# Attention score bank layout and sink staging in the sliding-window block, plus tile sequencing in the conformer convolution block

A Trainium2 kernel in raw Bass, reviewed for correctness before it was run.

## The reference

~~~python
import math
import jax, jax.numpy as jnp
from jax import lax
import numpy as np
D_MODEL = 1024
BATCH = 1
SEQ = 512
DEPTH = 2
N_A_LAYERS = DEPTH // 2
N_B_LAYERS = DEPTH - N_A_LAYERS
EPS = 1e-6
A_HEADS = 8
A_DK = 128
A_DV = 256
A_QK_W = A_HEADS * A_DK
A_V_W = A_HEADS * A_DV
A_CONV_CH = 2 * A_QK_W + A_V_W
A_IN_W = A_CONV_CH + A_V_W + 2 * A_HEADS
CONV_W = 4
CHUNK = 64
B_Q_HEADS = 32
B_KV_HEADS = 4
B_GROUP = B_Q_HEADS // B_KV_HEADS
B_HD = 64
B_W = B_Q_HEADS * B_HD
B_KV_W = B_KV_HEADS * B_HD
WINDOW = 128
BLOCK = 128
N_BUCKETS = 32
MAX_DIST = 128
def rms_norm(x, g):
    xf = x.astype(jnp.float32)
    y = xf * lax.rsqrt(jnp.mean(xf * xf, axis=-1, keepdims=True) + EPS)
    return (y * g.astype(jnp.float32)).astype(x.dtype)
def l2_norm(x):
    xf = x.astype(jnp.float32)
    return xf * lax.rsqrt(jnp.sum(xf * xf, axis=-1, keepdims=True) + EPS)
def causal_depthwise_conv(x, w):
    c = x.shape[-1]
    return lax.conv_general_dilated(
        x, w[:, None, :].astype(x.dtype), window_strides=(1,),
        padding=[(CONV_W - 1, 0)], dimension_numbers=("NWC", "WIO", "NWC"),
        feature_group_count=c)
def chunk_gated_delta_rule(q, k, v, g, beta):
    B, T, H, _ = q.shape
    N = T // CHUNK
    def chunks(t):
        return t.reshape(B, N, CHUNK, H, -1).transpose(0, 1, 3, 2, 4)
    q, k, v = chunks(q), chunks(k), chunks(v)
    g = jnp.cumsum(g.reshape(B, N, CHUNK, H).transpose(0, 1, 3, 2), axis=-1)
    beta = beta.reshape(B, N, CHUNK, H).transpose(0, 1, 3, 2)
    tri = jnp.tril(jnp.ones((CHUNK, CHUNK), dtype=bool))
    strict = jnp.tril(jnp.ones((CHUNK, CHUNK), dtype=bool), -1)
    decay = jnp.exp(jnp.where(tri, g[..., :, None] - g[..., None, :], -jnp.inf))
    kk = jnp.einsum("bnhcd,bnhsd->bnhcs", k, k)
    lower = jnp.where(strict, beta[..., :, None] * kk * decay, 0.0)
    rhs = jnp.concatenate([v * beta[..., None], k * (beta * jnp.exp(g))[..., None]], axis=-1)
    sol = lax.linalg.triangular_solve(lower, rhs, left_side=True, lower=True, unit_diagonal=True)
    u, w = sol[..., :A_DV], sol[..., A_DV:]
    qk = jnp.einsum("bnhcd,bnhsd->bnhcs", q, k) * decay
    q_dec = q * jnp.exp(g)[..., None]
    k_dec = k * jnp.exp(g[..., -1:] - g)[..., None]
    g_last = jnp.exp(g[..., -1])
    def step(S, inp):
        qk_i, qd_i, kd_i, u_i, w_i, gl_i = inp
        v_new = u_i - jnp.einsum("bhck,bhkv->bhcv", w_i, S)
        o = jnp.einsum("bhck,bhkv->bhcv", qd_i, S) + jnp.einsum("bhcs,bhsv->bhcv", qk_i, v_new)
        S = S * gl_i[..., None, None] + jnp.einsum("bhck,bhcv->bhkv", kd_i, v_new)
        return S, o
    xs = tuple(t.swapaxes(0, 1) for t in (qk, q_dec, k_dec, u, w, g_last))
    S0 = jnp.zeros((B, H, A_DK, A_DV), jnp.float32)
    _, o = lax.scan(step, S0, xs)
    return o.transpose(1, 0, 3, 2, 4).reshape(B, T, H, A_DV)
def gated_deltanet_mixer(h, w_in, conv_w, a_log, dt_bias, o_gain, w_out):
    B, T, _ = h.shape
    proj = h @ w_in
    qkv, z, ab = jnp.split(proj, [A_CONV_CH, A_CONV_CH + A_V_W], axis=-1)
    qkv = jax.nn.silu(causal_depthwise_conv(qkv, conv_w))
    q, k, v = jnp.split(qkv, [A_QK_W, 2 * A_QK_W], axis=-1)
    q = l2_norm(q.reshape(B, T, A_HEADS, A_DK)) * (A_DK ** -0.5)
    k = l2_norm(k.reshape(B, T, A_HEADS, A_DK))
    v = v.reshape(B, T, A_HEADS, A_DV).astype(jnp.float32)
    b_logit, a_logit = jnp.split(ab.astype(jnp.float32), 2, axis=-1)
    beta = jax.nn.sigmoid(b_logit)
    g = -jnp.exp(a_log.astype(jnp.float32)) * jax.nn.softplus(a_logit + dt_bias.astype(jnp.float32))
    o = chunk_gated_delta_rule(q, k, v, g, beta)
    o = rms_norm(o, o_gain) * jax.nn.silu(z.reshape(B, T, A_HEADS, A_DV).astype(jnp.float32))
    return o.reshape(B, T, A_V_W).astype(h.dtype) @ w_out
def shared_kv(x, kv_norm, w_kv, k_gain):
    B, T, _ = x.shape
    nb = T // BLOCK
    kv = rms_norm(x, kv_norm) @ w_kv
    k, v = jnp.split(kv, 2, axis=-1)
    k = rms_norm(k.reshape(B, T, B_KV_HEADS, B_HD), k_gain)
    v = v.reshape(B, T, B_KV_HEADS, B_HD)
    def band(t):
        tb = t.reshape(B, nb, BLOCK, B_KV_HEADS, B_HD)
        prev = jnp.concatenate([jnp.zeros_like(tb[:, :1]), tb[:, :-1]], axis=1)
        return jnp.concatenate([prev, tb], axis=2)
    return band(k), band(v)
def t5_causal_bucket(dist):
    n = np.maximum(dist, 0)
    max_exact = N_BUCKETS // 2
    large = max_exact + (np.log(np.maximum(n, 1) / max_exact) / np.log(MAX_DIST / max_exact)
                         * (N_BUCKETS - max_exact)).astype(np.int64)
    large = np.minimum(large, N_BUCKETS - 1)
    return np.where(n < max_exact, n, large).astype(np.int32)
def band_bias_and_mask(rel_bias, seq):
    nb = seq // BLOCK
    qi = np.arange(BLOCK)[:, None]
    s = np.arange(2 * BLOCK)[None, :]
    dist = qi + BLOCK - s
    in_window = (dist >= 0) & (dist < WINDOW)
    bias = rel_bias.astype(jnp.float32)[jnp.asarray(t5_causal_bucket(dist))]
    bias = bias.transpose(2, 0, 1).reshape(B_KV_HEADS, B_GROUP, BLOCK, 2 * BLOCK)
    key_pos = np.arange(nb)[:, None] * BLOCK - BLOCK + s
    mask = in_window[None] & (key_pos >= 0)[:, None, :]
    return bias, jnp.asarray(mask)
def swa_sink_mixer(h, w_in, q_gain, sinks, w_out, k_band, v_band, bias, mask):
    B, T, _ = h.shape
    nb = T // BLOCK
    q, z = jnp.split(h @ w_in, 2, axis=-1)
    q = rms_norm(q.reshape(B, T, B_Q_HEADS, B_HD), q_gain) * (B_HD ** -0.5)
    q = q.reshape(B, nb, BLOCK, B_KV_HEADS, B_GROUP, B_HD)
    logits = jnp.einsum("bnqkgd,bnskd->bnkgqs", q, k_band).astype(jnp.float32) + bias
    logits = jnp.where(mask[None, :, None, None], logits, -jnp.inf)
    sink = sinks.astype(jnp.float32).reshape(B_KV_HEADS, B_GROUP)[..., None, None]
    m = jnp.maximum(jnp.max(logits, axis=-1, keepdims=True), sink)
    p = jnp.exp(logits - m)
    probs = p / (jnp.sum(p, axis=-1, keepdims=True) + jnp.exp(sink - m))
    o = jnp.einsum("bnkgqs,bnskd->bnqkgd", probs.astype(v_band.dtype), v_band)
    o = o.reshape(B, T, B_W) * jax.nn.silu(z)
    return o @ w_out
def first_inputs(seed: int = 0) -> dict:
    key = jax.random.key(seed)
    ks = jax.random.split(key, 20)
    f = jnp.float32
    D = D_MODEL
    nA, nB = N_A_LAYERS, N_B_LAYERS
    def nrm(k, shape, scale):
        return jax.random.normal(k, shape, f) * scale
    dt = jnp.exp(jax.random.uniform(ks[5], (nA, A_HEADS), f, math.log(1e-3), math.log(1e-1)))
    return {
        "x": nrm(ks[0], (BATCH, SEQ, D), 1.0),
        "a_norm": 1.0 + nrm(ks[1], (nA, D), 0.02),
        "a_w_in": nrm(ks[2], (nA, D, A_IN_W), D ** -0.5),
        "a_conv": nrm(ks[3], (nA, CONV_W, A_CONV_CH), CONV_W ** -0.5),
        "a_A_log": jnp.log(jax.random.uniform(ks[4], (nA, A_HEADS), f, 1.0, 16.0)),
        "a_dt_bias": dt + jnp.log(-jnp.expm1(-dt)),
        "a_o_gain": 1.0 + nrm(ks[6], (nA, A_DV), 0.02),
        "a_w_out": nrm(ks[7], (nA, A_V_W, D), A_V_W ** -0.5),
        "kv_norm": 1.0 + nrm(ks[8], (D,), 0.02),
        "w_kv": nrm(ks[9], (D, 2 * B_KV_W), D ** -0.5),
        "k_gain": 1.0 + nrm(ks[10], (B_HD,), 0.02),
        "rel_bias": nrm(ks[11], (N_BUCKETS, B_Q_HEADS), 0.5),
        "b_norm": 1.0 + nrm(ks[12], (nB, D), 0.02),
        "b_w_in": nrm(ks[13], (nB, D, 2 * B_W), D ** -0.5),
        "b_q_gain": 1.0 + nrm(ks[14], (nB, B_HD), 0.02),
        "b_sinks": nrm(ks[15], (nB, B_Q_HEADS), 0.5),
        "b_w_out": nrm(ks[16], (nB, B_W, D), B_W ** -0.5),
    }
def first_block(x, a_norm, a_w_in, a_conv, a_A_log, a_dt_bias, a_o_gain, a_w_out,
              kv_norm, w_kv, k_gain, rel_bias,
              b_norm, b_w_in, b_q_gain, b_sinks, b_w_out):
    bias, mask = band_bias_and_mask(rel_bias, x.shape[1])
    k_band = v_band = None
    for layer in range(DEPTH):
        if layer < N_A_LAYERS:
            i = layer
            x = x + gated_deltanet_mixer(rms_norm(x, a_norm[i]), a_w_in[i], a_conv[i], a_A_log[i],
                                         a_dt_bias[i], a_o_gain[i], a_w_out[i])
            if layer == N_A_LAYERS - 1:
                k_band, v_band = shared_kv(x, kv_norm, w_kv, k_gain)
        else:
            j = layer - N_A_LAYERS
            x = x + swa_sink_mixer(rms_norm(x, b_norm[j]), b_w_in[j], b_q_gain[j], b_sinks[j],
                                   b_w_out[j], k_band, v_band, bias, mask)
    return x
N_MIXERS = 2
POOL_WINDOWS = (2, 4, 8, 16)
N_POOL_GROUPS = len(POOL_WINDOWS)
POOL_GROUP_DIM = D_MODEL // N_POOL_GROUPS
CONV_KERNEL = 31
D_FF = ((8 * D_MODEL // 3 + 255) // 256) * 256
RMS_EPS = 1e-6
LN_EPS = 1e-5
FFN_RESIDUAL_WEIGHT = 0.5
N_POOL_LAYERS = len(range(0, DEPTH, N_MIXERS))
N_CONV_LAYERS = len(range(1, DEPTH, N_MIXERS))
def rmsnorm(x, g):
    xf = x.astype(jnp.float32)
    y = xf * lax.rsqrt(jnp.mean(xf * xf, axis=-1, keepdims=True) + RMS_EPS)
    return (y * g.astype(jnp.float32)).astype(x.dtype)
def layernorm(x, g, b):
    xf = x.astype(jnp.float32)
    mu = jnp.mean(xf, axis=-1, keepdims=True)
    xc = xf - mu
    var = jnp.mean(xc * xc, axis=-1, keepdims=True)
    y = xc * lax.rsqrt(var + LN_EPS) * g.astype(jnp.float32) + b.astype(jnp.float32)
    return y.astype(x.dtype)
def swiglu_ffn(x, w_in, w_out):
    gate, up = jnp.split(x @ w_in, 2, axis=-1)
    return (jax.nn.silu(gate) * up) @ w_out
def pool_mixer(x, w_pool, b_pool, scale):
    B, S, D = x.shape
    xf = x.astype(jnp.float32)
    c = jnp.concatenate([jnp.zeros((B, 1, D), jnp.float32), jnp.cumsum(xf, axis=1)], axis=1)
    t = jnp.arange(S)
    parts = []
    for g, w in enumerate(POOL_WINDOWS):
        cg = c[..., g * POOL_GROUP_DIM:(g + 1) * POOL_GROUP_DIM]
        lo = jnp.clip(t - w // 2, 0, S)
        hi = jnp.clip(t - w // 2 + w, 0, S)
        cnt = (hi - lo).astype(jnp.float32)
        win_sum = jnp.take(cg, hi, axis=1) - jnp.take(cg, lo, axis=1)
        parts.append(win_sum / cnt[None, :, None])
    pooled = jnp.concatenate(parts, axis=-1) - xf
    pooled = pooled.astype(x.dtype).reshape(B, S, N_POOL_GROUPS, POOL_GROUP_DIM)
    y = jnp.einsum('bsgc,gcd->bsgd', pooled, w_pool).reshape(B, S, D) + b_pool
    return y * scale
def conformer_conv(x, w_pw1, b_pw1, w_dw, b_dw, ln_g, ln_b, w_pw2, b_pw2):
    D = x.shape[-1]
    a, gate = jnp.split(x @ w_pw1 + b_pw1, 2, axis=-1)
    h = a * jax.nn.sigmoid(gate)
    h = lax.conv_general_dilated(
        h, w_dw[:, None, :], window_strides=(1,),
        padding=[(CONV_KERNEL // 2, CONV_KERNEL // 2)],
        dimension_numbers=('NWC', 'WIO', 'NWC'),
        feature_group_count=D) + b_dw
    h = jax.nn.silu(layernorm(h, ln_g, ln_b))
    return h @ w_pw2 + b_pw2
def second_inputs(seed: int = 0) -> dict:
    key = jax.random.key(seed)
    ks = jax.random.split(key, 16)
    D, F, K = D_MODEL, D_FF, CONV_KERNEL
    nrm = lambda k, shape, s: jax.random.normal(k, shape, jnp.float32) * s
    return {
        "x": nrm(ks[0], (BATCH, SEQ, D), 1.0),
        "norm_g": 1.0 + nrm(ks[1], (DEPTH, 3, D), 0.05),
        "ffn_w_in": nrm(ks[2], (DEPTH, 2, D, 2 * F), D ** -0.5),
        "ffn_w_out": nrm(ks[3], (DEPTH, 2, F, D), F ** -0.5),
        "pool_w": nrm(ks[4], (N_POOL_LAYERS, N_POOL_GROUPS, POOL_GROUP_DIM, POOL_GROUP_DIM), POOL_GROUP_DIM ** -0.5),
        "pool_b": nrm(ks[5], (N_POOL_LAYERS, D), 0.02),
        "pool_scale": 1.0 + nrm(ks[6], (N_POOL_LAYERS, D), 0.1),
        "conv_w_pw1": nrm(ks[7], (N_CONV_LAYERS, D, 2 * D), D ** -0.5),
        "conv_b_pw1": nrm(ks[8], (N_CONV_LAYERS, 2 * D), 0.02),
        "conv_w_dw": nrm(ks[9], (N_CONV_LAYERS, K, D), K ** -0.5),
        "conv_b_dw": nrm(ks[10], (N_CONV_LAYERS, D), 0.02),
        "conv_ln_g": 1.0 + nrm(ks[11], (N_CONV_LAYERS, D), 0.05),
        "conv_ln_b": nrm(ks[12], (N_CONV_LAYERS, D), 0.02),
        "conv_w_pw2": nrm(ks[13], (N_CONV_LAYERS, D, D), D ** -0.5),
        "conv_b_pw2": nrm(ks[14], (N_CONV_LAYERS, D), 0.02),
        "final_g": 1.0 + nrm(ks[15], (D,), 0.05),
    }
def second_block(x, norm_g, ffn_w_in, ffn_w_out, pool_w, pool_b, pool_scale,
              conv_w_pw1, conv_b_pw1, conv_w_dw, conv_b_dw, conv_ln_g, conv_ln_b,
              conv_w_pw2, conv_b_pw2, final_g):
    for i in range(DEPTH):
        x = x + FFN_RESIDUAL_WEIGHT * swiglu_ffn(rmsnorm(x, norm_g[i, 0]), ffn_w_in[i, 0], ffn_w_out[i, 0])
        h = rmsnorm(x, norm_g[i, 1])
        j = i // N_MIXERS
        if i % N_MIXERS == 0:
            x = x + pool_mixer(h, pool_w[j], pool_b[j], pool_scale[j])
        else:
            x = x + conformer_conv(h, conv_w_pw1[j], conv_b_pw1[j], conv_w_dw[j], conv_b_dw[j],
                                   conv_ln_g[j], conv_ln_b[j], conv_w_pw2[j], conv_b_pw2[j])
        x = x + FFN_RESIDUAL_WEIGHT * swiglu_ffn(rmsnorm(x, norm_g[i, 2]), ffn_w_in[i, 1], ffn_w_out[i, 1])
    return rmsnorm(x, final_g)
def setup_inputs(seed=0):
    out = dict(first_inputs(seed))
    for name, value in second_inputs(seed + 1).items():
        if name != "x":
            out[name + "_2"] = value
    return out
def reference(
    x, a_norm, a_w_in, a_conv, a_A_log, a_dt_bias, a_o_gain, a_w_out, kv_norm, w_kv, k_gain,
    rel_bias, b_norm, b_w_in, b_q_gain, b_sinks, b_w_out, norm_g_2, ffn_w_in_2, ffn_w_out_2,
    pool_w_2, pool_b_2, pool_scale_2, conv_w_pw1_2, conv_b_pw1_2, conv_w_dw_2, conv_b_dw_2,
    conv_ln_g_2, conv_ln_b_2, conv_w_pw2_2, conv_b_pw2_2, final_g_2,
):
    x = first_block(
        x, a_norm, a_w_in, a_conv, a_A_log, a_dt_bias, a_o_gain, a_w_out, kv_norm, w_kv, k_gain,
        rel_bias, b_norm, b_w_in, b_q_gain, b_sinks, b_w_out,
    )
    return second_block(
        x, norm_g_2, ffn_w_in_2, ffn_w_out_2, pool_w_2, pool_b_2, pool_scale_2, conv_w_pw1_2,
        conv_b_pw1_2, conv_w_dw_2, conv_b_dw_2, conv_ln_g_2, conv_ln_b_2, conv_w_pw2_2,
        conv_b_pw2_2, final_g_2,
    )
_drawn_inputs = setup_inputs
def setup_inputs(seed=0):
    import zlib
    import numpy as np
    out = dict(_drawn_inputs(seed))
    spreads = {}
    factors = {'a_norm': 2.756,
     'a_o_gain': 4.891,
     'kv_norm': 8.0,
     'k_gain': 8.0,
     'b_norm': 8.0,
     'b_q_gain': 8.0,
     'b_sinks': 64.0,
     'pool_b_2': 200.0,
     'conv_b_pw1_2': 200.0,
     'conv_b_dw_2': 200.0,
     'conv_ln_b_2': 200.0,
     'conv_b_pw2_2': 200.0,
     'norm_g_2': 8.0,
     'ffn_w_in_2': 4.272,
     'ffn_w_out_2': 4.262,
     'pool_w_2': 2.956,
     'pool_scale_2': 32.184,
     'conv_w_pw1_2': 35.339,
     'conv_w_dw_2': 35.662,
     'conv_ln_g_2': 64.0,
     'conv_w_pw2_2': 26.998}
    for name, (base, spread) in spreads.items():
        noise = np.random.default_rng([zlib.crc32(name.encode()), seed]).standard_normal(out[name].shape)
        drawn = base * np.exp(spread * noise) if base else spread * noise
        out[name] = __import__('jax').numpy.asarray(drawn.astype(out[name].dtype))
    for name, factor in factors.items():
        out[name] = (out[name] * factor).astype(out[name].dtype)
    return out
~~~

## The kernel before

This version failed with a data race:

~~~text
PsumBankConflict: PSUM bank conflict (core 0): PE WRITE(ps) and the earlier PE WRITE(ps) both use PSUM bank 0, partitions 0-31, and nothing orders them: the earlier instruction is PE instruction #3196 and engine PE is only synchronized with PE instructions through #3195. PSUM collision: two Tensor Engine matmuls from different row tiles (stationary operands at SBUF partitions 0 and 64, tiling mode 64x128) write the same PSUM bank quadrant (partitions 0-127 and 0-127) without ordering. The PE array runs different row tiles of one tiling mode concurrently; on trn2 this is NRT error 1004 (PSUM_COLLISION) at 4 or more fp32 columns per matmul and silently wrong sums at 1-2 columns. Order the two with a semaphore wait, or put them on different banks. (neuron-cc's scheduler fences such pairs, in a pass concourse does not run; Tile serializes the accesses to each PSUM bank.)
Prior Instruction I-8115 :  PE Matmult wait:S[in_free]>=R[PE_tmp_8112] out=[dt.float32@ps_set:[[4096, 128], [1, 128]]] in=[dt.float32@k_cur_set+384:[[512, 64], [1, 128]], dt.float32@q_cur_set:[[1024, 64], [1, 128]]] start_tensor_calc=True stop_tensor_calc=True tile_size=(64, 128) tile_position=(0, 0) 
Current Instruction I-8116 :  PE Matmult out=[dt.float32@ps_set+256:[[4096, 128], [1, 128]]] in=[dt.float32@k_cur_set+33152:[[512, 64], [1, 128]], dt.float32@q_cur_set+65536:[[1024, 64], [1, 128]]] start_tensor_calc=True stop_tensor_calc=True tile_size=(64, 128) tile_position=(64, 0) 
~~~

Parts that the change does not touch are left out, as marked.

~~~python
import math
from contextlib import ExitStack
import numpy as np
import concourse.bass as bass
from concourse import mybir
F32 = mybir.dt.float32
F32R = mybir.dt.float32r
ACT = mybir.ActivationFunctionType
ALU = mybir.AluOpType
P = 128
D = 1024
T = 512
KC = D // P
TC = T // P
A_HEADS, A_DK, A_DV, TAPS = 8, 128, 256, 4
A_QK_W, A_V_W = A_HEADS * A_DK, A_HEADS * A_DV
A_Z0 = 2 * A_QK_W + A_V_W
A_AB0 = A_Z0 + A_V_W
A_PAIRS = A_HEADS // 2
B_HEADS, B_KV, B_HD = 32, 4, 64
B_W, B_KV_W = B_HEADS * B_HD, B_KV * B_HD
WINDOW = 128
BUCKETS, MAX_DIST = 32, 128
FF = 2816
FF_STEPS = FF // 256
DW = 31
DW_PAD = DW // 2
POOL_PAD = 8
LEVELS = 7
TILE = 2048
MASKED = -1e30
EPS, LN_EPS = 1e-6, 1e-5
A_BODY = "IIIIIIOO"
B_BODY = "IIO"
FF_TILES = "II" + "IIO" * (FF_STEPS - 1) + "O"
TILES = A_BODY * A_PAIRS + "II" + B_BODY * 8
T_KV = len(A_BODY) * A_PAIRS
T_B = T_KV + 2
T_FF = [len(TILES)]
TILES += FF_TILES
T_POOL = len(TILES)
# ... lines 42 to 52 left out
CHUNKS = {"I": 2, "O": 8, "P": 8}
CHUNK_CREDIT, SPLIT_CREDIT, IN_CREDIT, OUT_CREDIT = 1, 2, 4, 8
# ... lines 55 to 86 left out
DW_ROWS = DW * KC
PARAMS = {}
# ... lines 89 to 102 left out
def build(nc, x, a_norm, a_w_in, a_conv, a_A_log, a_dt_bias, a_o_gain, a_w_out, kv_norm, w_kv,
# ... lines 104 to 107 left out
    with ctx:
        def sb(name, shape, dt=F32, into=ctx):
            return into.enter_context(nc.sbuf_tensor(name, shape, dt))
        def sem(name):
            return ctx.enter_context(nc.semaphore(name))
# ... lines 113 to 137 left out
        NORM_COLS = 7 * T
# ... lines 139 to 151 left out
        with ExitStack() as s:
# ... lines 153 to 161 left out
            decay = sb("decay", [P, 2, T], into=s)
            expg = sb("expg", [P, 2, T], into=s)
            lower_T = sb("lower_T", [P, 2, T], into=s)
            qk_T = sb("qk_T", [P, 2, T], into=s)
            k_dec = sb("k_dec", [P, 2, T], into=s)
            v_beta = sb("v_beta", [P, 2, TC, A_DV], into=s)
            v_new = sb("v_new", [P, 2, A_DV], into=s)
            state = sb("state", [P, 2, A_DV], into=s)
            z_gate = sb("z_gate", [P, 2, T], into=s)
        inv_T, inv, prod, neg_wT, k_bg = g_wide, b_wide, masked, decay, expg
        o_out = v_beta[:].rearrange("p a c v -> p (a c v)").rearrange("p (n t) -> p n t", t=T)
        with ExitStack() as s:
            sb("below_b", [P, NORM_COLS], into=s)
            k_rev = sb("k_rev", [P, B_KV, T], into=s)
            v_rev = sb("v_rev", [P, TC, B_KV, B_HD], into=s)
            k_cur = sb("k_cur", [P, T], into=s)
            v_cur = sb("v_cur", [P, TC, 3 * B_HD], into=s)
            bias_cur = sb("bias_cur", [P, 2, 4, 2 * P], into=s)
            small = {k: sb("row_" + k, [P, 2, 4], into=s) for k in ("max", "top", "neg", "sinkd", "sinke", "sum", "den", "inv")}
            with ExitStack() as s2:
                kvf = sb("kvf", [P, 4, T], into=s2)
                kv_sq = sb("kv_sq", [P, 2, T], into=s2)
                k_tok = sb("k_tok", [P, TC, B_KV, 2, B_HD], into=s2)
                v_tok = sb("v_tok", [P, TC, B_KV_W], into=s2)
            q_cur = sb("q_cur", [P, 2, T], into=s)
            q_sq = sb("q_sq", [P, 2, T], into=s)
            zb_gate = sb("zb_gate", [P, 2, T], into=s)
            probs = sb("probs", [P, 2, 4, 2 * P], into=s)
            probs_T = sb("probs_T", [P, 2, 2, 4, P], into=s)
        with ExitStack() as s:
            sb("below_c", [P, NORM_COLS], into=s)
            f_gate = sb("f_gate", [P, 2, T], into=s)
            f_hid = sb("f_hid", [P, 2, T], into=s)
            pool_h = sb("pool_h", [P, KC, T + 2 * POOL_PAD], into=s)
            pool_s = sb("pool_s", [P, 2, T + 2 * POOL_PAD], into=s)
            inv_cnt = sb("inv_cnt", [P, 4, T], into=s)
            pool_y = sb("pool_y", [P, 2, T], into=s)
        with ExitStack() as s:
            sb("below_d", [P, NORM_COLS], into=s)
            glu = sb("glu", [P, KC, T + 2 * DW_PAD], into=s)
            glu_s = sb("glu_s", [P, 2, T], into=s)
            dw_y = sb("dw_y", [P, KC, T], into=s)
            ln_mean = sb("ln_mean", [P, T], into=s)
            y_tok = sb("y_tok", [P, TC, D], into=s)
        rel_scratch = nc.dram_tensor("rel_scratch", [B_HEADS, 3 * P], F32, kind="Internal").ap()
        rel_band = bass.AP(tensor=rel_scratch.tensor, offset=0, ap=[[3 * P, B_HEADS], [1, P], [1, 2 * P]])
        ps = ctx.enter_context(nc.psum_tensor("ps", [P, 8, T], F32))
# ... lines 209 to 227 left out
        SMALL = 16 * 5
# ... lines 229 to 237 left out
        def load(sp, t, src, i=None, period=0):
# ... lines 239 to 241 left out
            sp.dma_start(dst, src).then_inc(raw_loaded[t % 2], 16)
        def round_tile(act, t, i=None, period=0):
            act.wait_ge(raw_loaded[t % 2], at(lambda u: 16 * (u // 2 + 1), t, i, period))
            if t >= 2 or i is not None:
                act.wait_ge(chunk_done, at(lambda u: chunks_before(u - 1) + CHUNK_CREDIT, t, i, period))
            nc.scalar.activation(w_hi[:, t % 2], w_raw[:, t % 2], ACT.Copy).then_inc(hi_done, 1)
        def split_tile(dve, t, i=None, period=0):
            dve.wait_ge(hi_done, at(lambda u: u + 1, t, i, period))
            nc.vector.tensor_tensor(w_lo[:, t % 2], w_raw[:, t % 2], w_hi[:, t % 2].bitcast(F32),
                                    ALU.subtract).then_inc(lo_done, 1)
        def products(dst, terms, arrives=None):
            for k, (wh, wl, xh, xl) in enumerate(terms):
# ... lines 254 to 259 left out
            return m
        def pe_tile(pe, t, i=None, period=0, h_from=None, all_free=False):
            kind, slot = TILES[t], t % 2
            pe.wait_ge(lo_done, at(lambda u: u + 1 + SPLIT_CREDIT, t, i, period))
            wh, wl = w_hi[:, slot], w_lo[:, slot]
            if kind == "I":
                bank = 2 * ((in_before(t) // 2) % 2)
                pe.wait_ge(in_free, at(in_before, t, i, period) + (IN_CREDIT if all_free else IN_CREDIT - 2))
                for c in range(2):
                    terms = []
# ... lines 270 to 356 left out
        def dve_h(dve, m, q, gain, prev_tile=None):
# ... lines 358 to 360 left out
            for n in range(KC + 1):
# ... lines 362 to 366 left out
                if n >= 1:
                    dve.wait_ge(h_hi_ready, 8 * q + n)
                    nc.vector.tensor_tensor(h_lo[:, n - 1], n_h[:, (n - 1) % 2],
                                            h_hi[:, n - 1].bitcast(F32), ALU.subtract).then_inc(h_ready, 1)
        def act_h(act, q):
            for n in range(KC):
                act.wait_ge(hf_ready, 8 * q + n + 1)
                nc.scalar.activation(h_hi[:, n], n_h[:, n % 2], ACT.Copy).then_inc(h_hi_ready, 1)
        NA = len(A_BODY)
# ... lines 376 to 423 left out
        def act_gates(act):
# ... lines 425 to 435 left out
            gates_act.done("alog", nc.scalar.activation(a_neg[:], a_log[:], ACT.Exp))
            gates_dve.wait(act, "neg")
            cum = ps[:, 6, 0:32].rearrange("p (c h) -> p c h", h=8)
            tot = ps[:, 6, 32:64].rearrange("p (c h) -> p c h", h=8)
# ... lines 440 to 676 left out
        def pair_wait(eng, t, i=None, period=0):
            eng.wait_ge(pair_ready, at(lambda u: pairs_before(u) + 1, t, i, period))
        def dve_pair(dve, t, src, i=None, period=0):
            buf = pairs_before(t) % 2
            for d in range(2):
# ... lines 682 to 684 left out
        def dve_a(dve, i):
# ... lines 686 to 748 left out
            for l in lv:
# ... lines 750 to 757 left out
                for a in heads:
                    a_pe.wait(dve, f"X{l}{a}", i)
                    a_dve.done(f"U{l}{a}", v.tensor_tensor(inv_T[:, a], inv_T[:, a], ps[:, 6 + a], ALU.subtract))
            for c in range(TC - 1):
                for a in heads:
# ... lines 763 to 765 left out
                    else:
                        last = gate["last"][:, c, bass.ds(i * 2 + a, 1)]
                        ins = v.scalar_tensor_tensor(state[:, a], state[:, a], last, ps[:, 4 + a, A_DV:], ALU.mult, ALU.add)
                    a_dve.done(f"S{c}{a}", ins)
            for a in heads:
# ... lines 771 to 784 left out
            for a in heads:
                split_tile(dve, 5 + a, i, NA)
                for d in range(2):
                    dve.wait_ge(in_free, at(in_before, 4 + a, i, NA) + (d + 1 + IN_CREDIT))
                    a_dve.wait(dve, f"og{a}{d}", i)
                    ins = v.tensor_tensor(z_gate[:, d], z_gate[:, d], o_out[:, 2 * a + d], ALU.mult)
                    a_dve.done(f"gt{a}{d}", ins)
                dve_pair(dve, 6 + a, z_gate, i, NA)
            add_chunks(dve, 6, range(0, 4), i, NA)
            split_tile(dve, 7, i, NA)
            add_chunks(dve, 6, range(4, 8), i, NA)
            add_chunks(dve, 7, range(0, 4), i, NA)
            split_tile(dve, 8, i, NA)
            add_chunks(dve, 7, range(4, 8), i, NA)
        NB = 2 * len(B_BODY)
        kv_pe = Marks(sem("kv_pe"), ["ss", "rb0", "rb1", "kt", "vt", "kr0", "kr1", "kr2", "kr3", "vr"])
        kv_act = Marks(sem("kv_act"), ["sq0", "sq1", "root", "vt", "kr0", "kr1", "kr2", "kr3"])
        kv_dve = Marks(sem("kv_dve"), ["pad0", "pad1", "rinv", "rw0", "rw1", "n0", "n1", "kt0", "kt1", "vr"])
        blocks = range(TC)
        b_pe = Marks(sem("b_pe"), [f"{x}{pp}" for pp in range(2) for x in
                     ("ss", "rb0", "rb1", "S0", "S1", "pt0", "S2", "pv0", "pt1", "S3", "pv1", "pt2", "pv2",
                      "pt3", "pv3")])
        b_act = Marks(sem("b_act"), [f"{x}{pp}" for pp in range(2) for x in
                      (["sq0", "c0", "sq1", "c1"] + (["kc", "vc"] if pp == 0 else []) + ["root"]
                       + ["ex0", "se0", "ex1", "se1", "pc0", "ex2", "se2", "pc1", "ex3", "se3", "pc2", "pc3"])
                      if not x.startswith("c")])
        b_dve = Marks(sem("b_dve"), [f"{x}{pp}" for pp in range(2) for x in
                      ["rinv", "rw0", "rw1", "nq0", "nq1"]
                      + [y for step in ("T0", "T1", "N0", "T2", "N1", "D1", "T3", "N2", "D2", "N3", "D3")
                         for y in {"T": [f"add{step[1]}", f"top{step[1]}", f"neg{step[1]}", f"sd{step[1]}"],
                                   "N": [f"dn{step[1]}", f"ri{step[1]}", f"pn{step[1]}"],
                                   "D": [f"pd{step[1]}"]}[step[0]]]
                      + ["gt0", "gt1"]])
        def pe_kv(pe):
            mm, tr = nc.tensor.matmul, nc.tensor.transpose
            pe_tile(pe, T_KV, h_from=8)
            pe_tile(pe, T_KV + 1)
            out_all_free(pe, T_KV)
            for c in range(2):
                kv_act.wait(pe, f"sq{c}")
                for q in blocks:
                    o = 2 * (4 * c + q)
                    ins = mm(ps[:, 4, o:o + 2], kv_sq[:, c, q * P:q * P + P], half_ones[:], start=True, stop=True)
            kv_pe.done("ss", ins)
            for c in range(2):
                kv_dve.wait(pe, f"rw{c}")
                for q in blocks:
                    ins = mm(ps[:, 4 + c, q * P:q * P + P], kv_sq[:, c, q * P:q * P + P], ident[:], start=True, stop=True)
                kv_pe.done(f"rb{c}", ins)
            in_all_free(pe, T_B)
# ... lines 835 to 843 left out
            for j in range(B_KV):
                for q in blocks:
                    ins = mm(ps[:, 2 + j, (3 - q) * P:(4 - q) * P],
                             k_tok[:, q, j].rearrange("p u d -> p (u d)"), flip[:], start=True, stop=True)
                kv_pe.done(f"kr{j}", ins)
            kv_act.wait(pe, "vt")
            for q in blocks:
                o = (q % 2) * 256
                ins = mm(ps[:, 6 + q // 2, o:o + 256], flip[:], v_tok[:, q], start=True, stop=True)
            kv_pe.done("vr", ins)
        def act_kv(act):
            fn = nc.scalar.activation
            round_tile(act, T_KV + 1)
            for c in range(4):
                wait_chunk(act, T_KV + c // 2, c % 2)
# ... lines 859 to 867 left out
            for j in range(B_KV):
                kv_pe.wait(act, f"kr{j}")
                kv_act.done(f"kr{j}", fn(k_rev[:, j], ps[:, 2 + j], ACT.Copy))
            round_tile(act, T_B)
        def dve_kv(dve):
            v = nc.vector
            kv_dve.done("pad0", v.memset(v_cur[:, :, 0:B_HD], 0.0))
            kv_dve.done("pad1", v.memset(v_cur[:, :, 2 * B_HD:], 0.0))
            split_tile(dve, T_KV + 1)
            kv_act.wait(dve, "root")
            kv_dve.done("rinv", v.reciprocal(tok[:, 0:16], tok[:, 0:16]))
# ... lines 879 to 893 left out
            kv_dve.done("vr", v.tensor_copy(v_rev[:].rearrange("p q j d -> p (q j d)"),
                                            ps[:, 6:8].rearrange("p k t -> p (k t)")))
            split_tile(dve, T_B)
        def width(b):
            return P if b == 0 else 2 * P
        def pe_b(pe, j, pp):
            mm, tr = nc.tensor.matmul, nc.tensor.transpose
            t = T_B + 3 * pp
            pe_tile(pe, t, j, NB)
            pe_tile(pe, t + 1, j, NB)
            m = lambda name, ins: b_pe.done(f"{name}{pp}", ins)
            out_all_free(pe, t, j, NB)
            for c in range(2):
                b_act.wait(pe, f"sq{c}{pp}", j)
                for q in blocks:
                    o = 2 * (4 * c + q)
                    ins = mm(ps[:, 4, o:o + 2], q_sq[:, c, q * P:q * P + P], half_ones[:], start=True, stop=True)
            m("ss", ins)
            for c in range(2):
                b_dve.wait(pe, f"rw{c}{pp}", j)
                for q in blocks:
                    ins = mm(ps[:, 4 + c, q * P:q * P + P], q_sq[:, c, q * P:q * P + P], ident[:], start=True, stop=True)
                m(f"rb{c}", ins)
            def scores(b):
                if b == 0:
                    b_dve.wait(pe, f"nq1{pp}", j)
                    b_act.wait(pe, "vc0", j)
                    in_all_free(pe, t + 2, j, NB)
                elif b >= 2:
                    b_dve.wait(pe, f"add{b - 2}{pp}", j)
                for hh in range(4):
                    c, lo = hh // 2, B_HD * (hh % 2)
                    ins = mm(ps[:, 2 * (b % 2) + c, (hh % 2) * 256:(hh % 2) * 256 + width(b)],
                             q_cur[lo:lo + B_HD, c, b * P:b * P + P],
                             k_cur[lo:lo + B_HD, (3 - b) * P:(3 - b) * P + width(b)], start=True, stop=True)
                m(f"S{b}", ins)
            def turn(b):
                b_dve.wait(pe, f"pn{b}{pp}", j)
                if b:
                    b_act.wait(pe, f"pc{b - 1}{pp}", j)
                    if b > 1:
                        b_dve.wait(pe, f"pd{b - 1}{pp}", j)
                for half in range(width(b) // P):
                    for hh in range(4):
                        ins = tr(ps[:, 4 + half, hh * P:hh * P + P], probs[:, b % 2, hh, half * P:half * P + P], ident[:])
                m(f"pt{b}", ins)
            def values(b):
                b_act.wait(pe, f"pc{b}{pp}", j)
                if b:
                    b_dve.wait(pe, f"pd{b}{pp}", j)
                n, k = 2 * (width(b) // P), 0
                for half in range(width(b) // P):
                    for odd in range(2):
                        lo = B_HD * (1 - odd)
                        ins = mm(ps[:, 6 + b // 2, (b % 2) * 256:(b % 2) * 256 + 256],
                                 v_cur[:, b - half, lo:lo + 2 * B_HD],
                                 probs_T[:, b % 2, half, odd::2, :], start=k == 0, stop=k == n - 1)
# ... lines 951 to 963 left out
            values(3)
            pe_tile(pe, t + 2, j, NB)
        def act_b(act, j, pp):
            fn = nc.scalar.activation
            t = T_B + 3 * pp
            m = lambda name, ins: b_act.done(f"{name}{pp}", ins)
            round_tile(act, t + 1, j, NB)
            for c in range(2):
                wait_chunk(act, t, c, j, NB)
                m(f"sq{c}", fn(q_sq[:, c], ps[:, c], ACT.Square))
                fn(q_cur[:, c], ps[:, c], ACT.Copy).then_inc(in_free, 1)
            if pp == 0:
                m("kc", fn(k_cur[:], k_rev[:, bass.ds(j, 1), :].rearrange("p o t -> p (o t)"), ACT.Copy))
                m("vc", fn(v_cur[:, :, B_HD:2 * B_HD],
                           v_rev[:, :, bass.ds(j, 1), :].rearrange("p q o d -> p q (o d)"), ACT.Copy))
            round_tile(act, t + 2, j, NB)
            for c in range(2):
                wait_chunk(act, t + 1, c, j, NB)
# ... lines 982 to 984 left out
            def exps(b):
                b_dve.wait(act, f"neg{b}{pp}", j)
                for hh in range(4):
                    p = probs[:, b % 2, hh, 0:width(b)]
                    ins = fn(p, p, ACT.Exp, bias=small["neg"][:, b % 2, hh:hh + 1], accum_out=small["sum"][:, b % 2, hh:hh + 1])
                m(f"ex{b}", ins)
                b_dve.wait(act, f"sd{b}{pp}", j)
                m(f"se{b}", fn(small["sinke"][:, b % 2], small["sinkd"][:, b % 2], ACT.Exp))
            def copy(b):
                b_pe.wait(act, f"pt{b}{pp}", j)
# ... lines 995 to 1003 left out
            for c in range(2):
                b_dve.wait(act, f"gt{c}{pp}", j)
                fn(a_hi[:, pp, c], zb_gate[:, c], ACT.Copy).then_inc(a_hi_ready, 1)
            round_tile(act, t + 3, j, NB)
        def dve_b(dve, j, pp):
            v = nc.vector
            t = T_B + 3 * pp
            m = lambda name, ins: b_dve.done(f"{name}{pp}", ins)
            own = lambda name: b_dve.wait(dve, f"{name}{pp}", j)
            split_tile(dve, t + 1, j, NB)
            split_tile(dve, t + 2, j, NB)
            b_act.wait(dve, f"root{pp}", j)
            m("rinv", v.reciprocal(tok[:, 0:16], tok[:, 0:16]))
            own("rinv")
            for c in range(2):
                m(f"rw{c}", v.tensor_copy(
                    q_sq[:, c].rearrange("p (n d) -> p n d", d=B_HD),
                    tok[:, 8 * c:8 * c + 8].rearrange("p (n o) -> p n o", o=1).to_broadcast([P, 8, B_HD])))
            for c in range(2):
                b_pe.wait(dve, f"rb{c}{pp}", j)
                m(f"nq{c}", v.scalar_tensor_tensor(q_cur[:, c], q_cur[:, c], col("q_gain", 0), ps[:, 4 + c],
                                                   ALU.mult, ALU.mult))
            sink = sinks[:, bass.ds(j * 8 + 4 * pp, 4)]
            def tops(b):
                b_pe.wait(dve, f"S{b}{pp}", j)
                if b == 0:
                    dve.wait_ge(bias_loaded[pp], j * 16 + 16)
                w, r = width(b), {k: x[:, b % 2] for k, x in small.items()}
                dve.nop()
                for hh in range(4):
                    o = (hh % 2) * 256
                    ins = v.tensor_tensor_reduce(
                        out=probs[:, b % 2, hh, 0:w], in0=ps[:, 2 * (b % 2) + hh // 2, o:o + w],
                        in1=bias_cur[:, pp, hh, 0:w], scale=1.0, scalar=-3.0e38, op0=ALU.add, op1=ALU.max,
                        accum_out=r["max"][:, hh:hh + 1])
                m(f"add{b}", ins)
                own(f"add{b}")
                m(f"top{b}", v.tensor_tensor(r["top"], r["max"], sink, ALU.max))
                own(f"top{b}")
                m(f"neg{b}", v.tensor_scalar(r["neg"], r["top"], -1.0, None, ALU.mult))
                m(f"sd{b}", v.tensor_tensor(r["sinkd"], sink, r["top"], ALU.subtract))
            def norms(b):
                w, r = width(b), {k: x[:, b % 2] for k, x in small.items()}
                b_act.wait(dve, f"se{b}{pp}", j)
                m(f"dn{b}", v.tensor_tensor(r["den"], r["sum"], r["sinke"], ALU.add))
                own(f"dn{b}")
                m(f"ri{b}", v.reciprocal(r["inv"], r["den"]))
                own(f"ri{b}")
                p = probs[:, b % 2, :, 0:w]
                m(f"pn{b}", v.tensor_tensor(p, p, r["inv"].rearrange("p (h o) -> p h o", o=1).to_broadcast([P, 4, w]),
                                            ALU.mult))
            def copy(b):
                b_pe.wait(dve, f"pt{b}{pp}", j)
                m(f"pd{b}", v.tensor_copy(probs_T[:, b % 2, 1].rearrange("p h q -> p (h q)"), ps[:, 5]))
            tops(0)
            tops(1)
            norms(0)
            tops(2)
            norms(1)
# ... lines 1063 to 1069 left out
            for c in range(2):
                o = ps[:, 6:8].rearrange("p k (b c q) -> p c k b q", b=2, c=2)[:, c]
                z = zb_gate[:, c].rearrange("p (k b q) -> p k b q", k=2, b=2)
                m(f"gt{c}", v.tensor_tensor(z, z, o, ALU.mult))
            dve_pair(dve, t + 2, zb_gate, j, NB)
            add_chunks(dve, t + 2, range(0, 2), j, NB)
            split_tile(dve, t + 3, j, NB)
            add_chunks(dve, t + 2, range(2, 8), j, NB)
        f_silu = sem("f_silu")
        def ff_first(f):
            return T_FF[f]
        def pe_ff(pe, f, q):
            t = T_FF[f]
            pe_tile(pe, t, h_from=8 * q, all_free=True)
            pe_tile(pe, t + 1)
            with pe.Fori(0, FF_STEPS // 2) as i:
                for r in range(2):
                    for k in range(3):
                        pe_tile(pe, t + 2 + 3 * r + k, i, 6, all_free=k == 0)
            pe_tile(pe, t + 2 + 3 * (FF_STEPS - 1))
        def ff_silu(act, f, t, s, i=None):
            for c in range(2):
# ... lines 1092 to 1104 left out
        def act_ff(act, f):
            t = T_FF[f]
            round_tile(act, t + 1)
            round_tile(act, t + 2)
            ff_silu(act, f, t, 0)
# ... lines 1110 to 1179 left out
        POOL_CONSTS = 2 + 4 + sum((2 << g) - 1 for g in range(4))
        def dve_pool(dve, m, q, gain):
# ... lines 1182 to 1184 left out
            k = 0
            def step(ins):
                nonlocal k
                k += 1
                ins.then_inc(pool_step, 1)
                dve.wait_ge(pool_step, k)
            for n in range(KC + 1):
                if n < KC:
                    g, h = n // 2, pool_h[:, n]
                    step(v.scalar_tensor_tensor(h[:, POOL_PAD:POOL_PAD + T], xT[:, n], col(*gain(n)), n_rstd[:],
                                                ALU.mult, ALU.mult))
                    src, lo = h, 0
                    for lvl in range(g + 1):
# ... lines 1198 to 1201 left out
                        dst = pool_s[:, lvl % 2]
                        step(v.tensor_tensor(dst[:, a:b], src[:, a - back:b - back], src[:, a + ahead:b + ahead], ALU.add))
                        src = dst
                    step(v.tensor_tensor(pool_y[:, n % 2], src[:, POOL_PAD:POOL_PAD + T], inv_cnt[:, g], ALU.mult))
                    if n >= 2:
                        dve.wait_ge(h_ready, 8 * q + n - 1)
                    v.tensor_tensor(n_h[:, n % 2], pool_y[:, n % 2], h[:, POOL_PAD:POOL_PAD + T],
                                    ALU.subtract).then_inc(hf_ready, 1)
                if n >= 1:
                    dve.wait_ge(h_hi_ready, 8 * q + n)
                    v.tensor_tensor(h_lo[:, n - 1], n_h[:, (n - 1) % 2], h_hi[:, n - 1].bitcast(F32),
                                    ALU.subtract).then_inc(h_ready, 1)
            for n in range(8):
                wait_chunk(dve, T_POOL, n)
                step(v.tensor_scalar(pool_y[:, n % 2], ps[:, 4 + n % 4], col("pool_b", n), col("pool_scale", n),
                                     ALU.add, ALU.mult))
                v.tensor_tensor(xT[:, n], xT[:, n], pool_y[:, n % 2], ALU.add).then_inc(out_free, 1)
                if n == 1:
                    split_tile(dve, T_POOL + 1)
        NC = 2
        glu_act = sem("glu_act")
        glu_pad = sem("glu_pad")
        dw_step = sem("dw_step")
        ln_pe = Marks(sem("ln_pe"), ["sum", "mean"])
        ln_dve = Marks(sem("ln_dve"), ["mean", "wide", "copy"] + [f"c{n}" for n in range(KC)] + [f"n{n}" for n in range(KC)])
        ln_act = Marks(sem("ln_act"), [f"s{n}" for n in range(KC)])
        def pe_conv(pe, m, q):
            for k in range(NC):
                pe_tile(pe, T_PW1 + k, h_from=8 * q if k == 0 else None)
            with pe.Fori(0, KC // 2 - 1) as i:
                for k in range(NC):
                    pe_tile(pe, T_PW1 + NC + k, i, NC)
            in_all_free(pe, T_PW2)
            pe.wait_ge(dw_step, DW * KC)
            for c in range(TC):
                for n in range(KC):
                    ins = nc.tensor.matmul(ps[:, 0, c:c + 1], dw_y[:, n, c * P:c * P + P], ones[:, 0:1],
                                           start=n == 0, stop=n == KC - 1)
            ln_pe.done("sum", ins)
            ln_dve.wait(pe, "wide")
            for c in range(TC):
                ins = nc.tensor.matmul(ps[:, 1, c * P:c * P + P], n_rb[:, c * P:c * P + P], ident[:], start=True, stop=True)
            ln_pe.done("mean", ins)
            ln_dve.wait(pe, "copy")
            pe_stat(pe, m, T_PW2)
            for s in range(4):
                pe_tile(pe, T_PW2 + s)
        def act_glu(act, base, i=None):
            t = T_PW1 + base
            round_tile(act, t + 1, i, NC)
            round_tile(act, t + 2, i, NC)
            for c in range(2):
                wait_chunk(act, t + 1, c, i, NC)
                act.wait_ge(in_free, at(in_before, t, i, NC) + (2 * c - 2 + IN_CREDIT))
                bias = (col("pw1_b", KC + base + c) if i is None
                        else cols[:, bass.ds(i * 2 + (PARAMS["pw1_b"] + KC + base + c), 1)])
                nc.scalar.activation(glu_s[:, c], ps[:, 2 + c], ACT.Sigmoid, bias=bias).then_inc(glu_act, 1)
        def act_conv(act, m):
            act_glu(act, 0)
            with act.Fori(0, KC // 2 - 1) as i:
                act_glu(act, NC, i)
            act_squares(act, m, lambda e, n: ln_dve.wait(e, f"c{n}"), dw_y)
            act_root(act, m, 3)
            for n in range(KC):
                ln_dve.wait(act, f"n{n}")
                ln_act.done(f"s{n}", nc.scalar.activation(dw_y[:, n], dw_y[:, n], ACT.Silu, bias=col("ln_b", n),
                                                          scale=col("ln_g", n)))
                ln_act.wait(act, f"s{n}")
                buf = pairs_before(T_PW2 + n // 2) % 2
                if n >= 4:
                    wait_chunk(act, T_PW2 + n // 2 - 2, 7)
                nc.scalar.activation(a_hi[:, buf, n % 2], dw_y[:, n], ACT.Copy).then_inc(a_hi_ready, 1)
            for s in range(4):
                round_tile(act, T_PW2 + s + 1)
        def dve_glu(dve, base, i=None):
            v, t = nc.vector, T_PW1 + base
            split_tile(dve, t + 1, i, NC)
            split_tile(dve, t + 2, i, NC)
            for c in range(2):
                n = base + c
                wait_chunk(dve, t, c, i, NC)
                dve.wait_ge(glu_act, n + 1 if i is None else i * 2 + (n + 1))
                g = glu[:, n:n + 1] if i is None else glu[:, bass.ds(i * 2 + n, 1)]
                bias = col("pw1_b", n) if i is None else cols[:, bass.ds(i * 2 + (PARAMS["pw1_b"] + n), 1)]
                src = ps[:, c:c + 1, :]
                v.scalar_tensor_tensor(g[:, :, DW_PAD:DW_PAD + T], src, bias, glu_s[:, c:c + 1], ALU.add,
                                       ALU.mult).then_inc(in_free, 2)
            for c in range(2):
                n = base + c
                g = glu[:, n:n + 1] if i is None else glu[:, bass.ds(i * 2 + n, 1)]
                y = dw_y[:, n:n + 1] if i is None else dw_y[:, bass.ds(i * 2 + n, 1)]
                dve.wait_ge(in_free, at(in_before, t, i, NC) + (2 * c + 2 + IN_CREDIT))
                for j in range(DW):
                    def pc(r):
# ... lines 1296 to 1298 left out
                    if j == 0:
                        ins = v.tensor_scalar(y, src, tap, pc(PARAMS["dw_b"] + n), ALU.mult, ALU.add)
                    else:
                        done = DW * n + j
                        dve.wait_ge(dw_step, done if i is None else i * (2 * DW) + done)
                        ins = v.scalar_tensor_tensor(y, src, tap, y, ALU.mult, ALU.add)
                    ins.then_inc(dw_step, 1)
        def dve_conv(dve, m):
# ... lines 1307 to 1309 left out
            dve.wait_ge(glu_pad, 2)
            dve_glu(dve, 0)
            with dve.Fori(0, KC // 2 - 1) as i:
                dve_glu(dve, NC, i)
            ln_pe.wait(dve, "sum")
            ln_dve.done("mean", v.tensor_scalar(tok[:, 0:4], ps[:, 0, 0:4], 1.0 / D, None, ALU.mult))
            ln_dve.wait(dve, "mean")
            ln_dve.done("wide", v.tensor_copy(by_chunk(n_rb[:]), tok[:, 0:4].rearrange("p (c o) -> p c o", o=1)
                                              .to_broadcast([P, TC, P])))
            ln_pe.wait(dve, "mean")
            ln_dve.done("copy", v.tensor_copy(ln_mean[:], ps[:, 1]))
            ln_dve.wait(dve, "copy")
            for n in range(KC):
                ln_dve.done(f"c{n}", v.tensor_tensor(dw_y[:, n], dw_y[:, n], ln_mean[:], ALU.subtract))
            dve_rstd(dve, m)
            dve.wait_ge(rstd_ready, m + 1)
            for n in range(KC):
                ln_dve.done(f"n{n}", v.tensor_tensor(dw_y[:, n], dw_y[:, n], n_rstd[:], ALU.mult))
            for s in range(4):
                if s < 2:
                    dve_pair(dve, T_PW2 + s, dw_y[:, 2 * s:2 * s + 2])
                else:
                    pass
            for s in range(4):
                split_tile(dve, T_PW2 + s + 1)
                add_chunks(dve, T_PW2 + s, range(8), bias="pw2_b" if s == 3 else None)
                if s < 2:
                    dve_pair(dve, T_PW2 + s + 2, dw_y[:, 2 * s + 4:2 * s + 6])
        def sp_setup(sp):
            for q in range(TC):
                sp.dma_start(x_tok[:, q], x[0, q * P:q * P + P, :]).then_inc(x_loaded, 16)
        def over_partitions(v, n):
            return bass.AP(tensor=v.tensor, offset=v.offset, ap=[[0, P], [1, n]])
        def act_loads(act):
            ld = lambda dst, src: act.dma_start(dst, src).then_inc(small_loaded, 16)
            ld(wab_raw[:], a_w_in[0][:, A_AB0:A_AB0 + 16].rearrange("(k p) n -> p k n", p=P))
            ld(a_log[:], over_partitions(a_A_log, A_HEADS))
            ld(a_dt[:], over_partitions(a_dt_bias, A_HEADS))
            ld(sinks[:], over_partitions(b_sinks, B_HEADS))
            ld(rel_in[:], rel_bias)
            act.wait_ge(rows_clear, 1)
            n = 0
            for name, v, rows in (
                    ("a_conv", a_conv[0].rearrange("k (c p) -> (k c) p", p=P), TAPS * 32),
                    ("a_norm", a_norm[0].rearrange("(c p) -> c p", p=P), KC),
# ... lines 1355 to 1377 left out
        ROW_LOADS = 20
        setup_const = sem("setup_const")
        def gp_setup(pool):
            n = 0
            def step(ins):
                nonlocal n
                n += 1
                ins.then_inc(setup_const, 1)
                pool.wait_ge(setup_const, n)
            pool.memset(param_rows[:], 0.0).then_inc(rows_clear, 1)
            step(pool.memset(ident[:], 0.0))
            step(pool.affine_select(out=ident[:], in_=ident[:], compare_op=ALU.not_equal, fill=1.0, base=0,
                                    pattern=[[-1, P]], channel_multiplier=1))
            step(pool.memset(ones[:], 1.0))
            step(pool.affine_select(out=tri[:], in_=ones[:], compare_op=ALU.is_ge, fill=0.0, base=0,
                                    pattern=[[1, P]], channel_multiplier=-1))
            step(pool.memset(flip[:], 0.0))
            step(pool.affine_select(out=flip[:], in_=flip[:], compare_op=ALU.not_equal, fill=1.0, base=-(P - 1),
                                    pattern=[[1, P]], channel_multiplier=1))
            step(pool.memset(causal[:], 0.0))
            step(pool.affine_select(out=causal[:], in_=causal[:], compare_op=ALU.is_ge, fill=MASKED, base=0,
                                    pattern=[[1, P]], channel_multiplier=-1))
            step(pool.memset(half_ones[:], 0.0))
# ... lines 1401 to 1417 left out
        SETUP_CONSTS = 11 + 4 + 2 + 3 * (LEVELS - 1)
# ... lines 1419 to 1442 left out
        def dve_setup(dve):
# ... lines 1444 to 1451 left out
            dve.wait_ge(wab_round, 1)
            v.tensor_tensor(wab_lo[:], wab_raw[:], wab_hi[:].bitcast(F32), ALU.subtract).then_inc(wab_ready, 1)
            split_tile(dve, 0)
            dve.wait_ge(small_loaded, SMALL)
# ... lines 1456 to 1492 left out
        FF_W = [(0, 0), (0, 1), (1, 0), (1, 1)]
        T_A_END, T_B_END = T_KV, T_FF[0]
# ... lines 1495 to 1687 left out
_INS = ["x", "a_norm", "a_w_in", "a_conv", "a_A_log", "a_dt_bias", "a_o_gain", "a_w_out", "kv_norm", "w_kv",
# ... lines 1689 to 1691 left out
def kernel(**inputs):
# ... lines 1693 to 1698 left out
    for name in _INS:
        a = _np.ascontiguousarray(inputs[name])
        arrays[f"in_{name}_dram"] = a
        args.append(nc.dram_tensor(f"in_{name}_dram", a.shape, _mybir.dt.from_np(a.dtype), kind="ExternalInput").ap())
    out = nc.dram_tensor("out_dram", (1, T, D), F32, kind="ExternalOutput").ap()
# ... lines 1704 to 1707 left out
~~~

## The change

The change gives each 64-row half of the score matmuls its own PSUM bank, so that even and odd heads of a query pair, which use different row tiles of the PE array, never share one. The slice of sink logits for the current heads is first copied into a small double-buffered row tile, and that copy replaces the nop that carried the waits. In the convolution block the first tile of each looped pair waits for all input banks. The rounding, splitting and pairing of the last four weight tiles are interleaved with the work that consumes them.

~~~diff
--- before.py
+++ after.py
@@ -176,9 +176,9 @@
             v_rev = sb("v_rev", [P, TC, B_KV, B_HD], into=s)
             k_cur = sb("k_cur", [P, T], into=s)
             v_cur = sb("v_cur", [P, TC, 3 * B_HD], into=s)
             bias_cur = sb("bias_cur", [P, 2, 4, 2 * P], into=s)
-            small = {k: sb("row_" + k, [P, 2, 4], into=s) for k in ("max", "top", "neg", "sinkd", "sinke", "sum", "den", "inv")}
+            small = {k: sb("row_" + k, [P, 2, 4], into=s) for k in ("sink", "max", "top", "neg", "sinkd", "sinke", "sum", "den", "inv")}
             with ExitStack() as s2:
                 kvf = sb("kvf", [P, 4, T], into=s2)
                 kv_sq = sb("kv_sq", [P, 2, T], into=s2)
                 k_tok = sb("k_tok", [P, TC, B_KV, 2, B_HD], into=s2)
@@ -810,9 +810,9 @@
                       if not x.startswith("c")])
         b_dve = Marks(sem("b_dve"), [f"{x}{pp}" for pp in range(2) for x in
                       ["rinv", "rw0", "rw1", "nq0", "nq1"]
                       + [y for step in ("T0", "T1", "N0", "T2", "N1", "D1", "T3", "N2", "D2", "N3", "D3")
-                         for y in {"T": [f"add{step[1]}", f"top{step[1]}", f"neg{step[1]}", f"sd{step[1]}"],
+                         for y in {"T": [f"sk{step[1]}", f"add{step[1]}", f"top{step[1]}", f"neg{step[1]}", f"sd{step[1]}"],
                                    "N": [f"dn{step[1]}", f"ri{step[1]}", f"pn{step[1]}"],
                                    "D": [f"pd{step[1]}"]}[step[0]]]
                       + ["gt0", "gt1"]])
         def pe_kv(pe):
@@ -922,9 +922,9 @@
                 elif b >= 2:
                     b_dve.wait(pe, f"add{b - 2}{pp}", j)
                 for hh in range(4):
                     c, lo = hh // 2, B_HD * (hh % 2)
-                    ins = mm(ps[:, 2 * (b % 2) + c, (hh % 2) * 256:(hh % 2) * 256 + width(b)],
+                    ins = mm(ps[:, 2 * (b % 2) + hh % 2, c * 256:c * 256 + width(b)],
                              q_cur[lo:lo + B_HD, c, b * P:b * P + P],
                              k_cur[lo:lo + B_HD, (3 - b) * P:(3 - b) * P + width(b)], start=True, stop=True)
                 m(f"S{b}", ins)
             def turn(b):
@@ -1028,21 +1028,21 @@
                 b_pe.wait(dve, f"S{b}{pp}", j)
                 if b == 0:
                     dve.wait_ge(bias_loaded[pp], j * 16 + 16)
                 w, r = width(b), {k: x[:, b % 2] for k, x in small.items()}
-                dve.nop()
+                m(f"sk{b}", v.tensor_scalar(r["sink"], sink, 1.0, None, ALU.mult))
                 for hh in range(4):
-                    o = (hh % 2) * 256
+                    o = (hh // 2) * 256
                     ins = v.tensor_tensor_reduce(
-                        out=probs[:, b % 2, hh, 0:w], in0=ps[:, 2 * (b % 2) + hh // 2, o:o + w],
+                        out=probs[:, b % 2, hh, 0:w], in0=ps[:, 2 * (b % 2) + hh % 2, o:o + w],
                         in1=bias_cur[:, pp, hh, 0:w], scale=1.0, scalar=-3.0e38, op0=ALU.add, op1=ALU.max,
                         accum_out=r["max"][:, hh:hh + 1])
                 m(f"add{b}", ins)
                 own(f"add{b}")
-                m(f"top{b}", v.tensor_tensor(r["top"], r["max"], sink, ALU.max))
+                m(f"top{b}", v.tensor_tensor(r["top"], r["max"], r["sink"], ALU.max))
                 own(f"top{b}")
                 m(f"neg{b}", v.tensor_scalar(r["neg"], r["top"], -1.0, None, ALU.mult))
-                m(f"sd{b}", v.tensor_tensor(r["sinkd"], sink, r["top"], ALU.subtract))
+                m(f"sd{b}", v.tensor_tensor(r["sinkd"], r["sink"], r["top"], ALU.subtract))
             def norms(b):
                 w, r = width(b), {k: x[:, b % 2] for k, x in small.items()}
                 b_act.wait(dve, f"se{b}{pp}", j)
                 m(f"dn{b}", v.tensor_tensor(r["den"], r["sum"], r["sinke"], ALU.add))
@@ -1229,9 +1229,9 @@
             for k in range(NC):
                 pe_tile(pe, T_PW1 + k, h_from=8 * q if k == 0 else None)
             with pe.Fori(0, KC // 2 - 1) as i:
                 for k in range(NC):
-                    pe_tile(pe, T_PW1 + NC + k, i, NC)
+                    pe_tile(pe, T_PW1 + NC + k, i, NC, all_free=k == 0)
             in_all_free(pe, T_PW2)
             pe.wait_ge(dw_step, DW * KC)
             for c in range(TC):
                 for n in range(KC):
@@ -1270,10 +1270,10 @@
                 buf = pairs_before(T_PW2 + n // 2) % 2
                 if n >= 4:
                     wait_chunk(act, T_PW2 + n // 2 - 2, 7)
                 nc.scalar.activation(a_hi[:, buf, n % 2], dw_y[:, n], ACT.Copy).then_inc(a_hi_ready, 1)
-            for s in range(4):
-                round_tile(act, T_PW2 + s + 1)
+                if n in (1, 3, 5, 7):
+                    round_tile(act, T_PW2 + n // 2 + 1)
         def dve_glu(dve, base, i=None):
             v, t = nc.vector, T_PW1 + base
             split_tile(dve, t + 1, i, NC)
             split_tile(dve, t + 2, i, NC)
@@ -1324,16 +1324,16 @@
             dve_rstd(dve, m)
             dve.wait_ge(rstd_ready, m + 1)
             for n in range(KC):
                 ln_dve.done(f"n{n}", v.tensor_tensor(dw_y[:, n], dw_y[:, n], n_rstd[:], ALU.mult))
+            for s in range(2):
+                dve_pair(dve, T_PW2 + s, dw_y[:, 2 * s:2 * s + 2])
+                if s == 0:
+                    split_tile(dve, T_PW2 + 1)
             for s in range(4):
-                if s < 2:
-                    dve_pair(dve, T_PW2 + s, dw_y[:, 2 * s:2 * s + 2])
-                else:
-                    pass
-            for s in range(4):
-                split_tile(dve, T_PW2 + s + 1)
                 add_chunks(dve, T_PW2 + s, range(8), bias="pw2_b" if s == 3 else None)
+                if s < 3:
+                    split_tile(dve, T_PW2 + s + 2)
                 if s < 2:
                     dve_pair(dve, T_PW2 + s + 2, dw_y[:, 2 * s + 4:2 * s + 6])
         def sp_setup(sp):
             for q in range(TC):
~~~

## The check

The check is the build for the chip, then a run in the instruction-level simulator with its race detector on. The run must end, and the outputs must be finite and agree with the reference within bounds. The ways it can end:

A. it passes
B. a data race: two accesses to the same memory (SBUF, PSUM or DRAM) that nothing orders, a PSUM bank conflict among them
C. a semaphore race: a wait that different increments can meet, or an increment or clear that is not ordered with a wait and can change what the wait sees
D. deadlock or hang: instructions wait on each other for ever, whether the build finds the cycle, the simulator stops, or the run times out
E. NaN or inf turns up in an output or on the way
F. wrong values: finite, but they differ from the reference by more than the check allows
G. a read of memory that was never written or still holds another tile's data, or an access out of bounds
H. the build refuses the kernel: no space, an operand or instruction that the hardware rules do not allow, or a check of the builder such as low-precision accumulation
I. the chip stops the program with an error

## The review, before the run

**Score banks.** `scores` now writes `ps[:, 2 * (b % 2) + hh % 2, c * 256:...]`. Heads 0 and 2 start at partition 0 and go to the even bank at columns 0 and 256. Heads 1 and 3 start at partition 64 and go to the odd bank.
- No bank receives both row tiles, so the reported pair is gone. The second `start=True` in a bank clears written-bits but not data (the Trainium skill, "PSUM — Partial Sum Buffer"), and nothing accumulates here.
- The reader matches: `o = (hh // 2) * 256` with bank `2 * (b % 2) + hh % 2`.
- Reuse is ordered. `scores(0)` follows `in_all_free`, and `scores(b)` for b >= 2 waits on `add{b-2}`. The next pair's tiles follow `values(3)`, whose waits reach `add3` through `pt3` and `pn3`.
- Other matmuls shown in this block use all 128 partitions.

**Sink copy.**
- `sk{b}` precedes `add{b}` both in the code and in the Marks list, so `own(f"add{b}")` covers it before `top` and `sd` read `r["sink"]`.
- Slot b%2 is rewritten by `sk{b+2}` only after `norms(b)`, which waits `se{b}`; ACT issues that after `sd{b}`. Across `pp`, `norms(2)` and `norms(3)` close the same hazard.
- Marks per trip rise from 76 to 84, or 336 over four trips; the waits go through the same Marks list.
- The extra tile is 8 floats per partition. That scope totals about 17,224 floats, against 17,648 for the convolution scope, so the peak does not grow.

**Convolution pw1.**
- DVE frees two counts per chunk with `then_inc(in_free, 2)`. The earlier wait of `in_before(t)+2` would pass after chunk 0 while bank 1 was still unread.
- `all_free=k == 0` raises it to `in_before(t)+4`, which needs both. For k=1 the usual wait gives the same value.
- ACT's `glu_s` waits are `in_before(t)+2` and `+4`, which are exactly the previous pair's c=0 and c=1 reads.
- No cycle: PE waits for DVE's product, which needs the gate tile. ACT and DVE have already rounded and split that tile.

**Convolution pw2.** The last trip of `act_glu` and `dve_glu` prepares `T_PW2`.
- ACT then rounds `T_PW2+1`, `+2`, `+3`, `+4` after n = 1, 3, 5, 7. Each waits for the tile two earlier.
- DVE order is pair 0, split +1, pair 1, adds 0, split +2, pair 2, adds 1, split +3, pair 3, adds 2, split +4, adds 3.
- Round +2 needs tile 0, which needs only pair 0 and DVE's adds; DVE reaches those after pair 1, and n=2,3 supply pair 1 before that round.
- Round +3 follows n=5, so pair 2 is available and DVE reaches adds 1. Round +4 follows n=7, so pair 3 is available and DVE reaches adds 2.
- `a_hi` reuse at n=4 and n=6 waits for chunk 7 of tiles 0 and 1. The `a_lo` rewrites follow the matching adds.
- Four rounds and four splits still occur, so the next FF tile arrives ready.

**Layer norm.** PE waits 248 = `DW * KC` on `dw_step`, matching 31 taps times 8 chunks. Bank 0 is read by `mean` and bank 1 by `copy` before `pe_stat`.

**Indices and numerics.**
- Reversed keys, the Hankel bias band, the zero-padded `v_cur` halves and the `gt` rearrangement agree on head and token order.
- `top` includes the sink, so the denominator is near or above 1 and no exponent overflows. For b=0 only the first half of `probs_T` is read.

**Pool.** The stepped waits cover reuse of `pool_y`, and the `h_hi_ready` and `h_ready` waits that of `n_h`.

**Least trust.** The previous run stopped inside the first score group. The simulator has therefore not been shown to pass the rest of attention, the FF blocks, the pool or the convolution. Parts of their overlay setup and `add_chunks` are not shown. A missing order on a shared SBUF region there, or a layout slip, is the main remaining risk. The two waits now before a register-addressed `sk0` resemble the waits before the `dve_glu` product, so the build should accept them.

Chances: A 0.53, B 0.14, C 0.04, D 0.07, E 0.02, F 0.10, G 0.03, H 0.06, I 0.01.

Forecast: A

## The result

The version passed the check.

## Why

**Score banks.** The earlier run decides this place. It stopped on two score matmuls, with stationary operands at partitions 0 and 64, that wrote bank 0 with nothing ordering them. In the new code the bank follows the row tile: `ps[:, 2 * (b % 2) + hh % 2, c * 256:c * 256 + width(b)]`. For b = 0, heads 0 and 2 (partition 0) write bank 0 at columns 0 and 256, and heads 1 and 3 (partition 64) write bank 1. No score bank receives both row tiles within a group.

The reader had to change with it, and did: `o = (hh // 2) * 256` and `in0=ps[:, 2 * (b % 2) + hh % 2, o:o + w]`. Had only the writer changed, heads 1 and 2 would have taken each other's logits in every block (not run). Reuse of the two banks two groups later waits on `b_dve.wait(pe, f"add{b - 2}{pp}", j)`.

**Sink copy.** The copy sits before the reductions in the code, and `sk{b}` sits before `add{b}` in the list of marks. So `own(f"add{b}")` covers both, and `top` and `sd` read a finished `r["sink"]`. Per group of four heads (one `pp`) the list grows from 38 to 42 names, so 84 per trip and 336 over four trips. A name missing from the list, or placed after `add`, would have failed the assertion in `Marks.done` while the kernel is built (not run). The slot is written again two blocks later, after `norms(b)` has waited on `se{b}`, which ACT issues only after `sd{b}`.

**pw1 loop.** The DVE product reads one value bank and one `glu_s` half, then frees two counts with `.then_inc(in_free, 2)`. Let B be `in_before` of the pair's first tile. The plain wait is B + 2. It is met once the previous pair's c = 0 product is done, while bank 1 has not been read for c = 1. With `all_free=k == 0` the wait is B + 4, which needs both products. For k = 1 the plain wait is already (B + 2) + 2, the same number. By this reading the older wait left PE free to overwrite bank 1 during DVE's read. No run shows that, since the earlier run stopped before the convolution.

**pw2 tiles.** The eight `[128, 512]` output chunks cannot all hold a bank, because banks 0 to 3 serve the input tiles. PE therefore needs DVE's adds to finish a tile.

In the older order, ACT waited at n = 4 for chunk 7 of tile 0, and its rounds stood after that loop. DVE's `split_tile(dve, T_PW2 + s + 1)` stood before its adds. Read that way, ACT waits for PE, PE for DVE's adds, and DVE for ACT's round of tile 1: a cycle (not run).

In the new order the round of tile 1 follows n = 1. The round of tile 2 follows n = 3, when pair 1 is available and DVE can reach the adds of tile 0. The rounds after n = 5 and n = 7 repeat the pattern. DVE does split +1 after pair 0, and splits +2, +3 and +4 after the adds of tiles 0, 1 and 2. That is four rounds and four splits, as before.

**Not settled.** The pass shows that the whole set works in the simulator. It does not show which of the changes outside the score banks were needed, and it gives no margin on the numerical bounds. Code left out, such as `add_chunks` and `wait_chunk`, is vouched for only by the pass.

## On a chip

The Trainium skill ("ScalarE: Activation LUTs") gives table-based functions real error on silicon, `exp` measured up to 165 ULP, and nothing shown says whether the simulator models it; a chip run has still to confirm the numerical bounds. No chip run of this version is shown.

## The review in hindsight

The forecast was right. The step that decided it was assigning the four heads to banks with numbers, "Heads 0 and 2 start at partition 0 and go to the even bank", and then checking that the reader used the same mapping. The in_free count of `in_before(t)+2` against `+4`, and the trip through rounds, pairs, splits and adds, closed the two convolution suspicions.

One gap is real. The review checked that the new pw2 order has no cycle, but it did not trace the order being replaced. ACT's wait for chunk 7 at n = 4, with its rounds after the loop and DVE's split before its adds, reads as a cycle. Naming it would have explained why the change was made.

The acceptance of `sk0` with two waits before it rested on resemblance to the `dve_glu` product, not on a stated rule; the pass bears it out. The caution that earlier simulation had reached only the first score group was well founded.

## What to carry to other kernels

When operands start at different partition halves, list for each matmul its row tile and its output bank. Two row tiles of one tiling mode must not write one bank quadrant without ordering, and a new bank mapping must be changed in the reader as well. Where one increment frees several buffers, check that the waiter's count cannot be met while one of them is still unread. When work for the next tile is moved, walk each engine in code order and check that no engine's next step needs something that stands behind another engine's wait which in turn, directly or through a third engine, depends on that step.
